# A change to a kernel

A Trainium2 kernel in Tile. Each change is traced through the code before it is run; then its result is given, and at the end why.

## The inputs

From the reference program:

~~~python
D_MODEL = 1024
BATCH = 1
SEQ = 1024
DEPTH = 4
DEC_BATCH = 8
DEC_SEQ = 4
PAST_LEN = 4096
PAGE_SIZE = 128
N_MIXERS = 3
N_LAYERS_A = (DEPTH + 2) // 3
N_LAYERS_B = (DEPTH + 1) // 3
N_LAYERS_C = DEPTH // 3
D_CONV = D_MODEL
CONV_A_WIDTH = 3
N_HEADS = 16
HEAD_DIM = D_MODEL // N_HEADS
N_KV = 2
HPG = N_HEADS // N_KV
D_ATT = N_HEADS * HEAD_DIM
CMP_BLOCK = 32
SLC_BLOCK = 64
CMP_PER_SLC = SLC_BLOCK // CMP_BLOCK
TOP_N = 16
N_LOCAL = 2
WINDOW = 512
Q_BLOCK = 32
NEG_INF = -1e30
FORCE = 1e9
D_RNN = D_MODEL
N_RG_BLOCKS = 4
RG_BLOCK = D_RNN // N_RG_BLOCKS
CONV_C_WIDTH = 4
RG_C = 8.0
ALPHA = (2 * DEPTH) ** 0.25
BETA = (8 * DEPTH) ** -0.25
LN_EPS = 1e-5
kernel_name = 'hybrid_conv_nsa_rglru_deepnorm_step'
~~~

The reference program's inputs, by name, type and shape:

~~~text
x_prompt: float32 [1, 1024, 1024]
x_sample: float32 [8, 4, 1024]
cache_nsa_kv: float32 [1, 320, 128, 4, 2, 64]
cache_nsa_win: float32 [1, 8, 512, 2, 2, 64]
state_conv_a: float32 [2, 8, 2, 1024]
state_lru_h: float32 [1, 8, 1024]
state_lru_conv: float32 [1, 8, 3, 1024]
page_table: int32 [8, 32]
ln_g: float32 [4, 1024]
ln_b: float32 [4, 1024]
a_w_in: float32 [2, 1024, 4096]
a_conv_w: float32 [2, 3, 1024]
a_w_out: float32 [2, 1024, 1024]
b_w_in: float32 [1, 1024, 2864]
b_w_cmp: float32 [1, 2, 32, 2, 64]
b_w_out: float32 [1, 1024, 1024]
c_w_in: float32 [1, 1024, 2048]
c_conv_w: float32 [1, 4, 1024]
c_conv_b: float32 [1, 1024]
c_w_a: float32 [1, 4, 256, 256]
c_b_a: float32 [1, 1024]
c_w_x: float32 [1, 4, 256, 256]
c_b_x: float32 [1, 1024]
c_lam: float32 [1, 1024]
c_w_out: float32 [1, 1024, 1024]
~~~

## The kernel

This version passes the check below. Parts that the changes do not touch are left out, as marked.

~~~python
from contextlib import ExitStack
import numpy as np
import concourse.bass as bass
import concourse.tile as tile
from concourse import mybir
F32 = mybir.dt.float32
F32R = mybir.dt.float32r
I32 = mybir.dt.int32
AF = mybir.ActivationFunctionType
ALU = mybir.AluOpType
AX = mybir.AxisListType
PSUM = bass.MemoryType.PSUM
DRAM = bass.MemoryType.DRAM
P = 128
D = 1024
NCH = 8
TP = 1024
TS = 32
T = TP + TS
TC = 352
# ... lines 21 to 24 left out
BIG = 1e33
LNW = 2112
def shape_constants():
    f = np.float32
    p = np.arange(P)[:, None]
    out = {}
    a = np.arange(1024)[None] - 896
    posm = np.where(a <= p, a - p, -BIG).astype(f)
    w = np.arange(640)[None] - 512
# ... lines 34 to 40 stand in the diff
    r = np.arange(P)
    s, g, t, h = r // 64, r // 32 % 2, r // 8 % 4, r % 8
    slope = (f(2.0) ** (f(-8.0) * (np.arange(1, 17).astype(f)) / f(16))).astype(f)
    srow = slope[g * 8 + h][:, None]
    n = np.arange(128)[None]
    tt = t[:, None]
    out["srow"] = srow
    out["cb"] = (srow * (PAST + tt - (32 * n + 31)).astype(f)).astype(f)
# ... lines 49 to 53 left out
    for pr in range(4):
        kb, kt = np.arange(TS) // 4, np.arange(TS) % 4
# ... lines 56 to 63 left out
    for pr in range(4):
# ... lines 65 to 68 left out
    cols, at = {}, 0
# ... lines 70 to 72 left out
    return np.ascontiguousarray(np.concatenate(list(out.values()), 1).astype(f)), cols
CST, COLS = shape_constants()
SLOPES = (np.float32(2.0) ** (np.float32(-8.0) * (np.arange(1, 17).astype(np.float32)) / np.float32(16))).astype(np.float32)
R_G, R_B, R_CA, R_CC, R_CB, R_BA, R_BX, R_LAM, R_SA, R_SC, R_H = 0, 4, 8, 14, 18, 19, 20, 21, 22, 54, 78
NROWS = 86
class Trunk:
    def __init__(self, ctx, tc, io):
        self.ctx, self.tc, self.nc, self.io = ctx, tc, tc.nc, io
    def pool(self, name, bufs, stack=None, **kw):
        return (stack or self.ctx).enter_context(self.tc.tile_pool(name=name, bufs=bufs, **kw))
# ... lines 83 to 91 stand in the diff
        from concourse.masks import make_identity
        make_identity(nc, self.idf)
        self.ones_m = self.cp.tile([P, P], F32, name="ones_m")
# ... lines 95 to 107 stand in the diff
        return self.ws.tile([P, w], dt, name="ws", tag="ws")
    def ct(self, w=512, dt=F32):
        return self.cc.tile([P, w], dt, name="c", tag="c")
    def cst(self, name, dst):
        a, b = COLS[name]
        self.nc.sync.dma_start(dst, self.io["cst"][:, a:b])
    def params(self, pm):
        nc, io = self.nc, self.io
        self.PT = self.cp.tile([P, NCH, NROWS], F32, name="PT")
        st = self.wsl()
# ... lines 118 to 127 left out
            ps = pm.tile([P, 4, P], F32, name="aux", tag="aux")
# ... lines 129 to 132 left out
    def par(self, c, r):
        return self.PT[:, c, r:r + 1]
    def split(self, hi, lo, src, eng_hi="act", eng_lo="dve"):
        nc = self.nc
        if eng_hi == "act":
            nc.scalar.copy(hi, src)
        else:
            nc.vector.tensor_copy(hi, src)
        e = nc.vector if eng_lo == "dve" else nc.gpsimd
        e.tensor_sub(lo, src, hi.bitcast(F32))
    def get_w(self, key, fn):
        if key not in self.pre:
            self.pre[key] = fn()
        return self.pre.pop(key)
# ... lines 147 to 167 stand in the diff
        return pm.tile([P, 512], F32, name="mm", tag="mm")
    def aux(self, pm, dt=F32):
        return pm.tile([P, 512], dt, name="aux", tag="aux")
    def load_x(self, pm):
        nc, io = self.nc, self.io
        X = [self.view2(self.xt()) for _ in range(NCH)]
        toks = [(i * P, P) for i in range(8)] + [(TP, TS)]
        tiles = []
        for i, (t0, n) in enumerate(toks):
# ... lines 177 to 183 left out
        for grp in (toks[0:3], toks[3:6], toks[6:9]):
# ... lines 185 to 191 left out
    def out_phase(self, pm, wsrc, U, X, ln, lp, res=None, spill=None, final=None, nxt=()):
# ... lines 193 to 198 left out
        W = {}
        order = [(c, j) for c in range(5) for j in range(3)] + [(c, j) for j in range(3) for c in (5, 6, 7)]
        PIECES = ((0, 0), (P, 0), (224, 32))
        def norm(j):
# ... lines 203 to 220 left out
            for q, v in ((0, rs), (1, nb)):
                bp = self.aux(pm)
# ... lines 223 to 230 left out
            for c in range(NCH):
                d = self.ct(TC)
                xh, xl = X[c][:, 0, sl], X[c][:, 1, sl]
                nc.gpsimd.tensor_add(d, xh.bitcast(F32), xl.bitcast(F32))
                nc.vector.tensor_mul(d, d, RB[0])
                nc.vector.tensor_add(d, d, RB[1])
                nc.scalar.activation(d, d, AF.Identity, bias=self.par(c, R_B + ln), scale=self.par(c, R_G + ln))
                if spill is not None:
                    nc.sync.dma_start(spill[c][:, sl], d)
                if final is not None:
# ... lines 241 to 246 stand in the diff
                if c == NCH - 1:
                    self.fetch(nxt)
            sl = slice(j * TC, (j + 1) * TC)
            ps = self.mm(pm)[:, 0:TC]
            self.dense(ps, W[c], U, j)
            y = self.ct(TC)
            xh, xl = X[c][:, 0, sl], X[c][:, 1, sl]
            x = self.ct(TC)
            if res is None:
                nc.gpsimd.tensor_add(x, xh.bitcast(F32), xl.bitcast(F32))
# ... lines 257 to 286 left out
    def layer_a(self, pm, a, X, lp, side=None):
        nc, io = self.nc, self.io
        stt = nc.vector.scalar_tensor_tensor
        win = io["a_w_in"][a]
# ... lines 291 to 345 left out
        win = self.io["a_w_in"][a]
# ... lines 347 to 351 left out
        x, n, r, e, f, c, m, acc = (t[:, i] for i in range(8))
        ts = nc.vector.tensor_scalar
        tt = nc.vector.tensor_tensor
        stt = nc.vector.scalar_tensor_tensor
        ts(out=m, in0=lam, scalar1=-1.0, scalar2=0.0, op0=ALU.mult, op1=ALU.max)
        stt(out=x, in0=lam, scalar=-1.0, in1=lam, op0=ALU.mult, op1=ALU.max)
        ts(out=x, in0=x, scalar1=87.0, scalar2=0.0, op0=ALU.min, op1=ALU.add)
        magic = 12582912.0
        ts(out=n, in0=x, scalar1=1.4426950408889634, scalar2=magic, op0=ALU.mult, op1=ALU.add)
        ts(out=n, in0=n, scalar1=-magic, scalar2=0.0, op0=ALU.add, op1=ALU.add)
        stt(out=r, in0=n, scalar=-0.693359375, in1=x, op0=ALU.mult, op1=ALU.add)
        stt(out=r, in0=n, scalar=2.12194440e-4, in1=r, op0=ALU.mult, op1=ALU.add)
        ts(out=e, in0=r, scalar1=1.0 / 40320, scalar2=-1.0 / 5040, op0=ALU.mult, op1=ALU.add)
# ... lines 365 to 372 left out
        ts(out=f, in0=e, scalar1=2.0, scalar2=0.0, op0=ALU.add, op1=ALU.add)
# ... lines 374 to 376 left out
        ts(out=acc, in0=c, scalar1=1.0 / 17, scalar2=1.0 / 15, op0=ALU.mult, op1=ALU.add)
# ... lines 378 to 381 left out
        ts(out=m, in0=m, scalar1=2.0, scalar2=0.0, op0=ALU.mult, op1=ALU.add)
# ... lines 383 to 385 left out
        ts(out=hb[:, 0], in0=self.PT[:, :, R_BA], scalar1=0.5, scalar2=0.0, op0=ALU.mult, op1=ALU.add)
        ts(out=hb[:, 1], in0=self.PT[:, :, R_BX], scalar1=0.5, scalar2=0.0, op0=ALU.mult, op1=ALU.add)
        return sp, hb
    def layer_c(self, pm, X, lp):
        nc, io = self.nc, self.io
        stt = nc.vector.scalar_tensor_tensor
        win = io["c_w_in"][0]
# ... lines 393 to 494 left out
        prev = None
# ... lines 496 to 506 left out
        win = self.io["c_w_in"][0]
        return [(("c", c), lambda c=c: self.load_w(win[:, c * P:(c + 1) * P])) for c in (0, 1)]
    def make_final(self, pm):
        nc, io = self.nc, self.io
        yp = io["o_y_prompt"][0]
        ys = io["o_y_sample"].rearrange("b t f -> (b t) f")
        state = {}
# ... lines 514 to 533 left out
        nc, io = self.nc, self.io
# ... lines 535 to 537 left out
        src = io["page_table"].rearrange("b p -> p b")
# ... lines 539 to 550 left out
    def compress_part(self, b0):
        nc, io = self.nc, self.io
        acc = self.wsl(1024).rearrange("p (b f) -> p b f", b=4)
        for jg in range(8):
# ... lines 555 to 558 left out
            for b in range(b0, b0 + 4):
                G = self.big()[:, 0:2048]
# ... lines 561 to 573 left out
                yield
        nc.sync.dma_start(self.kcd[:, b0:b0 + 4], acc)
    def kv_weights(self, half, k2):
        nc = self.nc
        c0, nw = D + 384 * half, 384 + 48 * half
        pool, tag = (self.wp, "w") if k2 < 3 else (self.bp, "big")
        w = pool.tile([P, LNW], F32R, name=tag, tag=tag)[:, 0:4 * nw].rearrange("p (a k f) -> p a k f", a=2, k=2)
        st = self.wsl(2 * nw).rearrange("p (k f) -> p k f", k=2)
        nc.sync.dma_start(st, self.io["b_w_in"][0][k2 * 256:(k2 + 1) * 256, c0:c0 + nw].rearrange("(k p) f -> p k f", p=P))
# ... lines 583 to 608 stand in the diff
        win_p = io["o_nsa_win_prompt"][0, 0].rearrange("t c g d -> t (c g d)")
        win_s = io["o_nsa_win_sample"][0].rearrange("b t c g d -> b t (c g d)")
        nc.sync.dma_start(win_s[:, 0:508, :], io["cache_nsa_win"][0].rearrange("b t c g d -> b t (c g d)")[:, 4:512, :])
# ... lines 612 to 623 stand in the diff
            if half == 0:
                pc = self.aux(pm)[0:32, 0:256]
            for g4 in range(3):
                tts = range(4 * g4, min(4 * g4 + 4, 9))
                kn = []
                for tt in tts:
                    t0 = tt * P if tt < 8 else T - P
                    ps = self.mm(pm)[:, 0:nw]
                    n = 0
                    for k in range(NCH):
                        xh, xl = X[k][:, 0, t0:t0 + P], X[k][:, 1, t0:t0 + P]
# ... lines 635 to 639 left out
                    kv = self.ct(nw)
# ... lines 641 to 676 left out
                br = half
# ... lines 678 to 681 left out
                if g4 < 2:
                    put_k(br, ps, off + g4 * 512, 512)
                else:
                    self.split(KN[:, br, 0], KN[:, br, 1], ps[:, 96:128], "act", "dve")
            if half == 0:
                kc = self.ct(256)
                nc.vector.tensor_copy(kc[0:32], pc)
                v = kc[0:32, P:256].rearrange("p (g d) -> p g d", g=2)
                self.split(VC[:, :, 0:64], VC[:, :, 64:128], v, "dve", "dve")
# ... lines 691 to 725 stand in the diff
            kh, kl = ks[s]
# ... lines 727 to 738 stand in the diff
        self.cst("sel", sel)
        gm = bs.tile([32, 48], F32, name="gm")
        nc.vector.tensor_copy(gm, B["GS"][96:128])
        GR = bs.tile([P, 4, 3], F32, name="GR")
        ps = self.aux(pm)
        for pr in range(4):
            nc.tensor.matmul(ps[:, pr * 48:(pr + 1) * 48], sel[0:32, pr * P:(pr + 1) * P], gm, start=True, stop=True)
        gt = self.ct(192)
        gt4 = gt.rearrange("p (r b h) -> p r b h", r=4, b=3)
        for pr in range(4):
# ... lines 749 to 756 stand in the diff
            for h in range(16):
                g, hh, r0 = h // 8, h % 8, 64 * (h % 2)
                src = q2[r0:r0 + 64, a, h // 2].rearrange("p (r s t) -> p r s t", r=4, s=2)
                for s in range(2):
                    dst = QB[64 * g:64 * g + 64, a].rearrange("p (r s) m -> p r s m", s=2)[:, :, s]
                    dst = dst[:, :, 64 * s + 32 * g + hh:64 * s + 32 * g + 32:8]
                    eng = nc.vector.tensor_copy if h % 2 else nc.scalar.copy
                    eng(dst, src[:, :, s])
            yield
# ... lines 766 to 770 left out
        PC, DM = pcd[:, 0], pcd[:, 1]
        st = bs.tile([P, 4, 24], F32, name="dst")
        for pr in range(4):
# ... lines 774 to 778 left out
            kk = self.ct(512, F32R).rearrange("p (a n) -> p a n", a=2)
# ... lines 780 to 782 left out
            pcm, t = PC[:, pr], st[:, pr]
# ... lines 784 to 789 left out
            nc.tensor.matmul(ps[:, 0:P], gs, pcm, start=True, stop=True)
            sc = self.ct(512)
            nc.vector.tensor_reduce(out=sc[:, 0:64], in_=ps[:, 0:P].rearrange("p (n q) -> p n q", q=2), axis=AX.X, op=ALU.add)
            nc.vector.memset(sc[:, 0:1], 1e9)
            nc.vector.memset(sc[:, 63:65], 1e9)
            nc.vector.max(out=t[:, 8:16], in_=sc[:, 0:65])
            nc.vector.match_replace(out=sc[:, 128:193], in_to_replace=t[:, 8:16], in_values=sc[:, 0:65], imm_value=-1.0)
            nc.vector.max(out=t[:, 16:24], in_=sc[:, 128:193])
            nc.vector.match_replace(out=sc[:, 256:321], in_to_replace=t[:, 16:24], in_values=sc[:, 128:193], imm_value=-1.0)
# ... lines 799 to 808 stand in the diff
        st = bs.tile([P, 32], F32, name="st", tag="st", bufs=2)
        SN = bs.tile([P, 96], F32, name="SN", tag="SN", bufs=2)
        ntm = SN[:, 64:96]
        a = COLS["ntm"][0] + 32 * pr
        nc.sync.dma_start(ntm, io["cst"][:, a:a + 32])
        def keys(srcs):
            k = self.wp.tile([P, LNW], F32R, name="w", tag="w")[:, 0:2048].rearrange("p (s a n) -> p s a n", s=2, a=2)
            for s in range(2):
                tp = self.aux(pm)
# ... lines 818 to 821 left out
        S = [self.xt(F32)[:, 0:2048].rearrange("p (g f) -> p g f", g=4) for _ in range(2)]
        for br in range(2):
# ... lines 824 to 831 left out
        ks = keys([[wr[:, s, i, 0:P] for i in range(4)] for s in range(2)])
        wb = self.ct(512)
        self.cst("wb", wb)
        ps = self.mm(pm)
        self.scores(ps, QB, ks, pr, 512)
        SW = self.ct(512)
# ... lines 838 to 847 left out
                nc.gpsimd.tensor_scalar(bj[:, i], Dc["DM"][:, pr], -float(4 * jg + i), Dc["srow"], op0=ALU.add, op1=ALU.mult)
# ... lines 849 to 861 left out
        ex(SW, SW, AF.Exp, bias=mw, scale=-1.0, accum_out=st[:, 16:17])
# ... lines 863 to 873 left out
        out.update(S=S, SN=SN, SW=SW, wr=wr)
        yield
    def decode_values(self, pm, B, bs, pr, A, OS):
        nc, Dc = self.nc, self.Dc
        VN = B["VN"]
        S, SN, SW, wr = A["S"], A["SN"], A["SW"], A["wr"]
        fold = bs.tile([P, 64], F32, name="fold", tag="fold", bufs=1)
        self.cst("fold", fold)
        O = [pm.tile([P, 512], F32, name="oo", tag="oo")[:, 0:256] for _ in range(2)]
        cnt = [0, 0]
        total = 32 + 1 + 4 + 2
        def pv(ws, vs, n=P):
            k = len(ws)
            tp = self.aux(pm)
            for i, w in enumerate(ws):
                nc.tensor.transpose(tp[0:n, i * P:(i + 1) * P], w, self.idf)
            pt = self.wsl(1024, F32R)[:, 0:k * 256].rearrange("p (i s a r) -> p i s a r", i=k, s=2, a=2)
            src = tp[0:n, 0:k * P].rearrange("p (i s r) -> p i s r", i=k, s=2)
            nc.scalar.copy(pt[0:n, :, :, 0, :], src)
            nc.vector.tensor_sub(pt[0:n, :, :, 1, :], src, pt[0:n, :, :, 0, :].bitcast(F32))
            for i in range(k):
                for s in range(2):
                    nc.tensor.matmul(O[s], pt[0:n, i, s].rearrange("p a r -> p (a r)"), vs[s][i], start=cnt[s] == 0, stop=cnt[s] == total - 1)
                    cnt[s] += 1
# ... lines 898 to 909 left out
        for br in range(2):
# ... lines 911 to 928 left out
        ps = self.aux(pm)
        for s in range(2):
            nc.tensor.matmul(ps[:, s * 64:(s + 1) * 64], os_[:, s, 0:P], fold, start=True, stop=True)
        for g in range(2):
            for par in range(2):
                for s in range(2):
                    b = 2 * pr + s
                    src = ps[64 * g:64 * g + 64, s * 64 + 32 * g:s * 64 + 32 * g + 32].rearrange("p (t h) -> p t h", t=4)[:, :, par::2]
                    dst = OS[64 * par:64 * par + 64, 4 * g:4 * g + 4, 4 * b:4 * b + 4].rearrange("p c t -> p t c")
                    nc.vector.tensor_copy(dst, src)
        yield
    def decode(self, pm, B, bs, OS):
        prev = None
        for pr in range(5):
            A = {}
            sg = self.decode_scores(pm, B, bs, pr, A) if pr < 4 else iter(())
            vg = self.decode_values(pm, B, bs, pr - 1, prev, OS) if prev is not None else iter(())
            while True:
                a, b = next(sg, 0), next(vg, 0)
# ... lines 948 to 1008 stand in the diff
            nc.vector.reciprocal(st[:, 6:9], st[:, 3:6])
# ... lines 1010 to 1025 stand in the diff
                while i < len(grp):
                    ty, kb, qi = grp[i]
                    two = i + 1 < len(grp) and grp[i + 1][:2] == (ty, kb)
# ... lines 1029 to 1043 stand in the diff
                    S = Ss[qi]
                    if ty == 0:
                        src = S[:, 0:P]
                    elif ty == 1:
                        src = S[:, 32 + kb * P:32 + (kb + 1) * P]
                    else:
                        o = 1056 + kb * P - max(0, (i0 + qi + 1) * P - 640)
                        src = S[:, o:o + P]
                    nc.tensor.transpose(tp[:, b * P:(b + 1) * P], src, self.idf)
                H, L = self.ct(512, F32R), self.ct(512, F32R)
# ... lines 1054 to 1147 stand in the diff
    def tile(self, shape, dtype, name, tag):
        return self.pool.tile(shape, dtype, name=name, tag=tag, bufs=self.bufs[tag])
def trunk(ctx, tc, io, layers="ABCA"):
    k = Trunk(ctx, tc, io)
    k.setup()
    def banks(stack, name):
        return Banks(k.pool(name, 1, stack, space=PSUM), {"mm": 5, "aux": 3})
# ... lines 1155 to 1160 stand in the diff
        pm = banks(c1, "pm_0")
        X = k.load_x(pm)
        k.params(pm)
        side = None
        if "B" in layers:
            k.cache_setup()
            side = k.compress_part(0)
        if layers[0] == "A":
            U = k.layer_a(pm, 0, X, lp, side)
            for _ in side or ():
                pass
            last = layers == "A"
            k.out_phase(pm, io["a_w_out"][0], U, X, 0, lp, final=k.make_final(pm) if last else None,
                        spill=xd if "B" in layers else None, nxt=k.first_b() if "B" in layers else ())
# ... lines 1175 to 1179 left out
    if "B" in layers:
        with ExitStack() as c1:
# ... lines 1182 to 1184 left out
            X = [k.view2(k.xt()) for _ in range(NCH)]
            last = fin == "B"
# ... lines 1187 to 1202 left out
        pm = banks(c1, "pm_3")
# ... lines 1204 to 1213 left out
def kernel(**inputs):
# ... lines 1215 to 1217 left out
    arrays, io = {}, {}
    for name in _INS:
        a = np.ascontiguousarray(inputs[name])
        arrays[f"in_{name}"] = a
        io[name] = nc.dram_tensor(f"in_{name}", a.shape, mybir.dt.from_np(a.dtype), kind="ExternalInput").ap()
    arrays["in_cst"] = CST
    io["cst"] = nc.dram_tensor("in_cst", CST.shape, F32, kind="ExternalInput").ap()
    for name, shape in _OUTS:
        io["o_" + name] = nc.dram_tensor(f"out_{name}", shape, F32, kind="ExternalOutput").ap()
# ... lines 1227 to 1231 left out
~~~

## The check

Each version is built for the chip and then run in the instruction-level simulator with its race detector on. The run must end, and the outputs must be finite and agree with the reference within bounds. A version can fail by a data race, a semaphore race, a deadlock, NaN or inf, wrong values, a read of memory that it has not written, or a refusal by the build. The simulator fills memory that was never written with NaN and refuses most reads of bytes that still belong to an earlier tile. Tile gives a tile its slot at its first write; tiles of one tag take their slots in the order in which the code first writes them, while other ready work may be reordered; a deadlock over slots is found when the kernel is built. The race detector takes semaphore waits and drains, with what follows from them, as order. Queue order serves between TensorE's matmuls and transposes, except in the row-tile case below; on another engine it does not order a compute instruction's write after an earlier compute instruction's read, whatever the distance. It also counts as data races, when nothing orders them, two engines on one PSUM bank and 32-partition quadrant, reads included; two matmuls from different row tiles of one tiling mode into one bank and quadrant; and two Pool instructions in which different Q7 cores both read or both write the same 16 partitions, the cores being counted from each operand's start partition. A wait on an engine's compute instruction covers its earlier compute instructions. Most reads of SBUF or PSUM bytes last written under another tensor's name are refused, padding included.

## Change 1, to the kernel above

~~~diff
--- before.py
+++ after.py
@@ -34,7 +34,7 @@
     posw = np.where((w <= p) & (p - w < 512), w - p, -BIG).astype(f)
     c = 32 * (np.arange(60)[None] - 28) + 31
     posc = np.where(c <= p, c - p, -BIG).astype(f)
-    out["posm"] = np.concatenate([posc, posm, posw], 1)
+    out["posm"] = -np.concatenate([posc, posm, posw], 1)
     out["eb"] = (np.arange(60)[None] == 28 + p // 32).astype(f)
     out["m31"] = (p >= 31).astype(f)
     out["idxb"] = ((p % 4) * 8 + np.arange(8)[None]).astype(f)
@@ -83,9 +83,8 @@
     def setup(self):
         nc = self.nc
         self.cp = self.pool("const", 1)
-        self.xp = self.pool("x", 8)
         self.wp = self.pool("w", 3)
-        self.bp = self.pool("big", 9)
+        self.bp = self.pool("big", 17)
         self.dp = self.pool("scratch", 1, space=DRAM)
         self.pre = {}
         self.idf = self.cp.tile([P, P], F32, name="idf")
@@ -95,13 +94,13 @@
         nc.vector.memset(self.ones_m, 1.0 / D)
     def work(self, stack, nws, ncc):
         self.nwork = getattr(self, "nwork", 0) + 1
-        self.ws = self.pool(f"ws{self.nwork}", nws, stack)
+        self.ws = self.pool(f"ws{self.nwork}", nws, stack) if nws else None
         self.cc = self.pool(f"c{self.nwork}", ncc, stack)
     def small(self, stack):
         self.nsmall = getattr(self, "nsmall", 0) + 1
         return self.pool(f"l{self.nsmall}", 1, stack)
     def xt(self, dt=F32R, w=LNW):
-        return self.xp.tile([P, w], dt, name="x", tag="x")
+        return self.bp.tile([P, w], dt, name="x", tag="big")
     def big(self, dt=F32, w=LNW):
         return self.bp.tile([P, w], dt, name="big", tag="big")
     def wsl(self, w=1088, dt=F32):
@@ -147,21 +146,32 @@
     def fetch(self, items):
         for key, fn in items:
             self.pre[key] = fn()
-    def load_w(self, src, lo="dve"):
+    def load_w(self, src, lo="dve", small=False):
         nc = self.nc
+        if small:
+            w = self.wp.tile([P, LNW], F32R, name="w", tag="w")[:, 0:2048].rearrange("p (a k f) -> p a k f", a=2, k=8)
+            for i in range(2):
+                st = self.ct(512).rearrange("p (k f) -> p k f", k=4)
+                nc.sync.dma_start(st, src[512 * i:512 * i + 512].rearrange("(k p) f -> p k f", p=P))
+                self.split(w[:, 0, 4 * i:4 * i + 4], w[:, 1, 4 * i:4 * i + 4], st, "act", lo)
+            return w
         st = self.wsl(1024).rearrange("p (k f) -> p k f", k=8)
         nc.sync.dma_start(st, src.rearrange("(k p) f -> p k f", p=P))
         w = self.wp.tile([P, LNW], F32R, name="w", tag="w")[:, 0:2048].rearrange("p (a k f) -> p a k f", a=2, k=8)
         self.split(w[:, 0], w[:, 1], st, "act", lo)
         return w
-    def dense(self, ps, w, X, j, last=None):
-        nc = self.nc
+    def dense(self, ps, w, X, j):
+        for _ in self.dense_steps(ps, w, X, slice(j * TC, (j + 1) * TC)):
+            pass
+    def dense_steps(self, ps, w, X, sl):
         n = 0
         for k in range(NCH):
-            xh, xl = X[k][:, 0, j * TC:(j + 1) * TC], X[k][:, 1, j * TC:(j + 1) * TC]
+            xh, xl = X[k][:, 0, sl], X[k][:, 1, sl]
             for a, b in ((w[:, 0, k], xh), (w[:, 0, k], xl), (w[:, 1, k], xh)):
-                nc.tensor.matmul(ps, a, b, start=n == 0, stop=n == 23)
+                self.nc.tensor.matmul(ps, a, b, start=n == 0, stop=n == 23)
                 n += 1
+            if k % 2:
+                yield
     def view2(self, t):
         return t[:, 0:2 * T].rearrange("p (a n) -> p a n", a=2)
     def mm(self, pm):
@@ -241,6 +251,8 @@
                     final(c, j, d)
                 else:
                     self.split(xh, xl, d, "act", "pool" if c % 4 == 0 else "dve")
+                    if spill is not None:
+                        nc.sync.dma_start(self.xs[c][:, :, sl].bitcast(F32), X[c][:, :, sl].bitcast(F32))
         for c, j in order:
             if c not in W:
                 W[c] = self.get_w((ln, "out", c), lambda: self.load_w(wsrc[:, c * P:(c + 1) * P]))
@@ -583,26 +595,53 @@
         self.split(w[:, 0], w[:, 1], st, "act", "dve")
         return w
     def first_b(self):
-        return [(("kv", 0, k2), lambda k2=k2: self.kv_weights(0, k2)) for k2 in range(3)]
-    def b_project(self, pm, X, bs, side):
+        win = self.io["b_w_in"][0]
+        return [(("q", c), lambda c=c: self.load_w(win[:, c * P:(c + 1) * P])) for c in range(3)]
+    def q_stack(self, q, ps, c, sl, n):
+        nc = self.nc
+        g = c // 4
+        rh, rl = slice(64 * g, 64 * g + 64), slice(64 - 64 * g, 128 - 64 * g)
+        for hl in range(2):
+            sc = -0.125 / float(SLOPES[2 * c + hl])
+            src = ps[64 * hl:64 * hl + 64, 0:n]
+            nc.scalar.activation(q[rh, hl, sl], src, AF.Copy, scale=sc)
+            nc.vector.scalar_tensor_tensor(out=q[rl, hl, sl], in0=src, scalar=sc, in1=q[rh, hl, sl].bitcast(F32), op0=ALU.mult, op1=ALU.subtract)
+    def q_tile(self):
+        return self.big(F32R)[:, 0:2048].rearrange("p (a n) -> p a n", a=2)
+    def b_queries(self, pm, X, bs):
+        nc = self.nc
+        win = self.io["b_w_in"][0]
+        QS = bs.tile([P, NCH, TS], F32, name="QS")
+        q0 = self.q_tile()
+        for c in range(NCH):
+            W = self.get_w(("q", c), lambda: self.load_w(win[:, c * P:(c + 1) * P]))
+            for j in range(3) if c == 0 else (3,):
+                ps = self.mm(pm)[:, 0:TC]
+                if j < 3:
+                    self.dense(ps, W, X, j)
+                    self.q_stack(q0, ps, 0, slice(j * TC, min((j + 1) * TC, TP)), TC if j < 2 else 320)
+                else:
+                    for _ in self.dense_steps(ps[:, 320:352], W, X, slice(TP, T)):
+                        pass
+                if j >= 2:
+                    nc.vector.tensor_scalar(out=QS[:, c], in0=ps[:, 320:352], scalar1=-0.125, scalar2=None, op0=ALU.mult)
+        return QS, q0
+    def b_project(self, pm, X, bs, ds, side):
         nc, io = self.nc, self.io
-        win = io["b_w_in"][0]
-        K = {}
-        for br in range(2):
-            for g in range(2):
-                K[br, g] = self.view2(self.big(F32R))
+        K = [self.big(F32R).rearrange("p (g n) -> p g n", g=2) for _ in range(2)]
+        KL = self.big(F32R).rearrange("p (b n) -> p b n", b=2)
         V = [self.big(F32R)[:, 0:2048].rearrange("p (g t f) -> p g t f", g=2, t=8) for _ in range(2)]
         VC = bs.tile([32, 2, P], F32R, name="VC")
-        KN = bs.tile([P, 2, 2, TS], F32R, name="KN")
-        VN = bs.tile([32, 2, 2, P], F32R, name="VN")
+        KN = ds.tile([P, 2, 2, TS], F32R, name="KN")
+        VN = ds.tile([32, 2, 2, P], F32R, name="VN")
         G = bs.tile([P, 8, 48], F32, name="G")
-        GS = bs.tile([P, 48], F32, name="GSm")
+        GS = ds.tile([P, 48], F32, name="GSm")
         wcm = self.ct(256)
         for q in range(4):
             nc.sync.dma_start(wcm[32 * q:32 * q + 32].rearrange("j (c f) -> j c f", c=2), io["b_w_cmp"][0].rearrange("c j g d -> j c (g d)"))
-        eb = bs.tile([P, 60], F32, name="eb")
+        eb = ds.tile([P, 60], F32, name="eb")
         self.cst("eb", eb)
-        m31 = bs.tile([P, 1], F32, name="m31")
+        m31 = ds.tile([P, 1], F32, name="m31")
         self.cst("m31", m31)
         rows_p = io["o_nsa_rows_prompt"][0, 0].rearrange("t c g d -> t (c g d)")
         rows_s = io["o_nsa_rows_sample"][0].rearrange("b t c g d -> (b t) (c g d)")
@@ -612,12 +651,12 @@
         def put_k(br, ps, g0, n):
             off = 32 if br == 0 else 0
             for g in range(2):
-                kd = K[br, g]
+                kd = K[br]
                 r0, r1 = slice(64 * g, 64 * g + 64), slice(64 - 64 * g, 128 - 64 * g)
                 sl = slice(g0, g0 + n)
-                nc.scalar.copy(kd[r0, 0, sl], ps[r0, 0:n])
-                nc.scalar.copy(kd[r1, 0, sl], ps[r0, 0:n])
-                nc.vector.tensor_sub(kd[0:64, 1, sl], ps[r0, 0:n], kd[r0, 0, sl].bitcast(F32))
+                nc.scalar.copy(kd[r0, g, sl], ps[r0, 0:n])
+                nc.scalar.copy(kd[r1, g, sl], ps[r0, 0:n])
+                nc.vector.tensor_sub(KL[r0, br, sl], ps[r0, 0:n], kd[r0, g, sl].bitcast(F32))
         for half in range(2):
             nw = 384 + 48 * half
             Wk = [self.get_w(("kv", half, k2), lambda: self.kv_weights(half, k2)) for k2 in range(4)]
@@ -691,35 +730,7 @@
                 ps = self.aux(pm)
                 nc.tensor.transpose(ps[:, 0:32], kc[0:32, 0:P], self.idf[0:32, 0:32])
                 put_k(0, ps, 0, 32)
-        qd = self.dp.tile([NCH, P, TP], F32, name="qd")
-        QS = bs.tile([P, NCH, TS], F32, name="QS")
-        for c in range(NCH):
-            W = self.load_w(win[:, c * P:(c + 1) * P])
-            next(side, None)
-            for j in range(3):
-                ps = self.mm(pm)[:, 0:TC]
-                self.dense(ps, W, X, j)
-                n = TC if j < 2 else 320
-                q = self.ct(TC)
-                nc.scalar.activation(q[:, 0:n], ps[:, 0:n], AF.Copy, scale=-0.125)
-                nc.sync.dma_start(qd[c][:, j * TC:j * TC + n], q[:, 0:n])
-                if j == 2:
-                    nc.vector.tensor_scalar(out=QS[:, c], in0=ps[:, 320:352], scalar1=-0.125, scalar2=None, op0=ALU.mult)
-        return dict(K=K, V=V, VC=VC, KN=KN, VN=VN, G=G, GS=GS, QS=QS, qd=qd)
-    def b_gate_path(self, pm, X, zd):
-        nc = self.nc
-        win = self.io["b_w_in"][0]
-        for c in range(NCH):
-            W = self.load_w(win[:, 1840 + c * P:1840 + (c + 1) * P])
-            for j in range(3):
-                sl = slice(j * TC, (j + 1) * TC)
-                ps = self.mm(pm)[:, 0:TC]
-                self.dense(ps, W, X, j)
-                th = self.ct(TC)
-                nc.scalar.activation(th, ps, AF.Tanh, scale=0.5)
-                nc.vector.scalar_tensor_tensor(out=th, in0=th, scalar=1.0, in1=ps, op0=ALU.add, op1=ALU.mult)
-                nc.sync.dma_start(zd[c][:, sl], th)
-                yield
+        return dict(K=K, KL=KL, V=V, VC=VC, KN=KN, VN=VN, G=G, GS=GS)
     def scores(self, ps, QB, ks, pr, n):
         m = 0
         for s in range(2):
@@ -727,12 +738,8 @@
             for a, k in ((0, kh), (0, kl), (1, kh)):
                 self.nc.tensor.matmul(ps[:, 0:n], QB[:, a, 2 * pr + s], k, start=m == 0, stop=m == 5)
                 m += 1
-    def decode_prepare(self, pm, B, bs):
-        nc, io = self.nc, self.io
-        ts = nc.vector.tensor_scalar
-        Dc = {}
-        srow = bs.tile([P, 1], F32, name="srow")
-        self.cst("srow", srow)
+    def decode_gates(self, pm, B, bs):
+        nc = self.nc
         ghm = bs.tile([P, 16], F32, name="ghm")
         self.cst("ghm", ghm)
         sel = self.ct(512)
@@ -749,8 +756,17 @@
             nc.vector.tensor_tensor(out=gt4[:, pr], in0=ps[:, pr * 48:(pr + 1) * 48].rearrange("p (b h) -> p b h", b=3),
                                     in1=ghm.unsqueeze(1).to_broadcast([P, 3, 16]), op=ALU.mult)
         nc.vector.tensor_reduce(out=GR, in_=gt4, axis=AX.X, op=ALU.add)
+        self.Dc["GR"] = GR
+        for pr in range(4):
+            pcm = self.Dc["PC"][:, pr]
+            nc.gpsimd.tensor_scalar(pcm, pcm, GR[:, pr, 0:1], 1.0, op0=ALU.mult, op1=ALU.mult)
+    def decode_prepare(self, pm, QS, bs):
+        nc, io = self.nc, self.io
+        ts = nc.vector.tensor_scalar
+        srow = bs.tile([P, 1], F32, name="srow")
+        self.cst("srow", srow)
         q2 = self.ct(512, F32R).rearrange("p (a c n) -> p a c n", a=2, c=NCH)
-        self.split(q2[:, 0], q2[:, 1], B["QS"], "dve", "dve")
+        self.split(q2[:, 0], q2[:, 1], QS, "dve", "dve")
         QB = self.big(F32R)[:, 0:2048].rearrange("p (a b m) -> p a b m", a=2, b=NB)
         nc.gpsimd.memset(QB.bitcast(F32), 0.0)
         for a in range(2):
@@ -799,10 +815,8 @@
             ts(out=sc[:, 384:448], in0=sc[:, 256:320], scalar1=0.0, scalar2=BIG, op0=ALU.is_ge, op1=ALU.mult)
             nc.vector.tensor_tensor(out=DM[:, pr].rearrange("p (n q) -> p n q", q=2), in0=di.rearrange("p (n q) -> p n q", q=2),
                                     in1=sc[:, 384:448].unsqueeze(2).to_broadcast([P, 64, 2]), op=ALU.add)
-            nc.gpsimd.tensor_scalar(pcm, pcm, GR[:, pr, 0:1], 1.0, op0=ALU.mult, op1=ALU.mult)
             yield
-        Dc.update(GR=GR, QB=QB, PC=PC, DM=DM, srow=srow)
-        self.Dc = Dc
+        self.Dc = dict(QB=QB, PC=PC, DM=DM, srow=srow)
     def decode_scores(self, pm, B, bs, pr, out):
         nc, io, Dc = self.nc, self.io, self.Dc
         QB, GR, KN = Dc["QB"], Dc["GR"], B["KN"]
@@ -948,61 +962,71 @@
                 if a == 0 and b == 0:
                     break
             prev = A
-    def prompt_attention(self, ctx, B, OS, zd, ud, bs):
+    def prompt_attention(self, ctx, B, X, q0, OS, ud, bs):
         nc = self.nc
-        K, V, VC, G = B["K"], B["V"], B["VC"], B["G"]
+        K, KL, V, VC, G = B["K"], B["KL"], B["V"], B["VC"], B["G"]
+        win = self.io["b_w_in"][0]
         psS = self.pool("psS", 2, ctx, space=PSUM)
-        psT = self.pool("psT", 3, ctx, space=PSUM)
+        psT = self.pool("psT", 2, ctx, space=PSUM)
         psO = self.pool("psO", 1, ctx, space=PSUM)
-        posm = self.big()
-        posm = posm[:, 0:1724]
+        psD = self.pool("psD", 1, ctx, space=PSUM)
+        zd = self.dp.tile([NCH, P, T], F32, name="zd")
+        pp = self.pool("att", 1, ctx)
+        posm = self.big()[:, 0:1724]
         self.cst("posm", posm)
         C0, S0, W0 = 0, 60, 60 + 1024
-        def smax(h, hl, q, bias, i, S):
-            g = h // 8
-            ks, kw = K[0, g], K[1, g]
+        ring = [self.big(), self.wp.tile([P, LNW], F32, name="w", tag="w")]
+        ring += [pp.tile([P, 1696], F32, name=f"pr{i}") for i in range(NRING - 2)]
+        NR = len(ring)
+        Q = {0: q0}
+        def smax(h, i, S):
+            g, hl = h // 8, h % 2
+            kr = slice(64 * g, 64 * g + 64)
+            q = Q[h // 2]
             n = (i + 1) * P
             W = min(n, 640)
             w0 = n - W
-            qs, qh = q[:, hl, i * P:(i + 1) * P], q[0:64, hl, i * P:(i + 1) * P]
-            def mm(o, k, a, b):
-                nc.tensor.matmul(o, qs, k[:, 0, a:b], start=True, stop=False)
-                nc.tensor.matmul(o, qh, k[0:64, 1, a:b], start=False, stop=True)
+            qs, qh = q[:, hl, i * P:(i + 1) * P], q[kr, hl, i * P:(i + 1) * P]
+            sl = float(SLOPES[h])
+            def mm(o, br, a, b):
+                nc.tensor.matmul(o, qs, K[br][:, g, a:b], start=True, stop=False)
+                nc.tensor.matmul(o, qh, KL[kr, br, a:b], start=False, stop=True)
             A = psS.tile([P, 2, 512], F32, name="A")
             wide = n + 32 > 512
             if not wide:
-                mm(A[:, 0, 0:n + 32], ks, 0, n + 32)
-                csl, ssl, bsl = A[:, 0, 0:32], A[:, 0, 32:32 + n], bias[:, S0 + 1024 - n:S0 + 1024]
+                mm(A[:, 0, 0:n + 32], 0, 0, n + 32)
+                csl, ssl, bsl = A[:, 0, 0:32], A[:, 0, 32:32 + n], posm[:, S0 + 1024 - n:S0 + 1024]
                 out = S[:, 32:32 + n]
             else:
                 w = n // 2
                 c0 = 32 if w + 32 <= 512 else 0
-                mm(A[:, 0, 0:c0 + w], ks, 32 - c0, 32 + w)
-                mm(A[:, 1, 0:w], ks, 32 + w, 32 + n)
+                mm(A[:, 0, 0:c0 + w], 0, 32 - c0, 32 + w)
+                mm(A[:, 1, 0:w], 0, 32 + w, 32 + n)
                 f = A.rearrange("p a b -> p (a b)")
                 ssl = f[:, c0:c0 + 2 * (512 - c0)].rearrange("p (a b) -> p a b", a=2)[:, :, 0:w]
                 csl = A[:, 0, 0:32]
-                bsl = bias[:, S0 + 1024 - n:S0 + 1024].rearrange("p (a b) -> p a b", a=2)
+                bsl = posm[:, S0 + 1024 - n:S0 + 1024].rearrange("p (a b) -> p a b", a=2)
                 out = S[:, 32:32 + n].rearrange("p (a b) -> p a b", a=2)
             yield
             Bq = psS.tile([P, 2, 512], F32, name="A")
             if W <= 512:
-                mm(Bq[:, 0, 0:W], kw, w0, n)
-                wsl, wbs, wout = Bq[:, 0, 0:W], bias[:, W0 + 640 - W:W0 + 640], S[:, 1056:1056 + W]
+                mm(Bq[:, 0, 0:W], 1, w0, n)
+                wsl, wbs, wout = Bq[:, 0, 0:W], posm[:, W0 + 640 - W:W0 + 640], S[:, 1056:1056 + W]
             else:
-                mm(Bq[:, 0, 0:320], kw, w0, w0 + 320)
-                mm(Bq[:, 1, 0:320], kw, w0 + 320, n)
-                wsl, wbs, wout = Bq[:, :, 0:320], bias[:, W0:W0 + 640].rearrange("p (a b) -> p a b", a=2), S[:, 1056:1696].rearrange("p (a b) -> p a b", a=2)
+                mm(Bq[:, 0, 0:320], 1, w0, w0 + 320)
+                mm(Bq[:, 1, 0:320], 1, w0 + 320, n)
+                wsl, wbs, wout = Bq[:, :, 0:320], posm[:, W0:W0 + 640].rearrange("p (a b) -> p a b", a=2), S[:, 1056:1696].rearrange("p (a b) -> p a b", a=2)
             if wide and c0 == 0:
-                mm(Bq[:, 0, 320:352], ks, 0, 32)
+                mm(Bq[:, 0, 320:352], 0, 0, 32)
                 csl = Bq[:, 0, 320:352]
             yield
             st = bs.tile([P, 9], F32, name="ast", tag="ast", bufs=4)
             def ttr(o, a, b, k):
-                nc.vector.tensor_tensor_reduce(out=o, in0=a, in1=b, scale=1.0, scalar=3e38, op0=ALU.add, op1=ALU.min, accum_out=st[:, k:k + 1])
+                nc.vector.tensor_tensor_reduce(out=o, in0=a, in1=b, scale=sl, scalar=3e38, op0=ALU.add, op1=ALU.min, accum_out=st[:, k:k + 1])
             ttr(out, ssl, bsl, 1)
-            ttr(S[:, 0:32], csl, bias[:, C0 + 28 - 4 * i:C0 + 60 - 4 * i], 0)
+            ttr(S[:, 0:32], csl, posm[:, C0 + 28 - 4 * i:C0 + 60 - 4 * i], 0)
             ttr(wout, wsl, wbs, 2)
+            yield
             parts = ((1, 32, n), (0, 0, 32), (2, 1056, W))
             for k, a, m in parts:
                 nc.scalar.activation(S[:, a:a + m], S[:, a:a + m], AF.Exp, bias=st[:, k:k + 1], scale=-1.0, accum_out=st[:, 3 + k:4 + k])
@@ -1010,16 +1034,19 @@
             for k, a, m in parts:
                 nc.gpsimd.tensor_scalar(S[:, a:a + m], S[:, a:a + m], G[:, i, 16 * k + h:16 * k + h + 1], st[:, 6 + k:7 + k], op0=ALU.mult, op1=ALU.mult)
             yield
-        def pv(h, i0, Ss, OF):
-            g, par = h // 8, h % 2
-            O = psO.tile([P, 256], F32, name="O")
+        O2 = psO.tile([P, 2, 256], F32, name="O")
+        def pv_groups(i0):
             full = [(0, 0)] + [(1, kb) for kb in range(i0 + 1)] + [(2, kb) for kb in range(max(0, i0 - 3), i0 + 1)]
-            single = [(1, i0 + 1, 1), (2, i0 + 1, 1)] + ([(2, i0 - 4, 0)] if i0 >= 4 else [])
             slots = []
             for ty, kb in full:
                 slots += [(ty, kb, 0), (ty, kb, 1)]
-            slots += single
-            total = 2 * (len(full) + len(single))
+            slots += [(1, i0 + 1, 1), (2, i0 + 1, 1)] + ([(2, i0 - 4, 0)] if i0 >= 4 else [])
+            return slots, [slots[a:a + 4] for a in range(0, len(slots), 4)]
+        def pv(unit, h, i0, Ss, OF):
+            g, par = h // 8, h % 2
+            O = O2[:, unit % 2]
+            slots, groups = pv_groups(i0)
+            total = 2 * len({(ty, kb) for ty, kb, _ in slots})
             done = [0]
             def mm(grp, H, L):
                 i = 0
@@ -1029,15 +1056,14 @@
                     w = 2 if two else 1
                     kk = 32 if ty == 0 else P
                     v = VC[:, g] if ty == 0 else V[ty - 1][:, g, kb]
-                    q0 = 0 if two else qi
+                    o0 = 0 if two else qi
                     for M in (H, L):
-                        nc.tensor.matmul(O[:, q0 * P:(q0 + w) * P], v[0:kk], M[0:kk, i * P:(i + w) * P], start=done[0] == 0, stop=done[0] == total - 1,
+                        nc.tensor.matmul(O[:, o0 * P:(o0 + w) * P], v[0:kk], M[0:kk, i * P:(i + w) * P], start=done[0] == 0, stop=done[0] == total - 1,
                                          skip_group_check=True)
                         done[0] += 1
                     i += w
             queue = []
-            for a in range(0, len(slots), 4):
-                grp = slots[a:a + 4]
+            for grp in groups:
                 n = len(grp) * P
                 tp = psT.tile([P, 512], F32, name="T")
                 for b, (ty, kb, qi) in enumerate(grp):
@@ -1054,94 +1080,141 @@
                 nc.scalar.copy(H[:, 0:n], tp[:, 0:n])
                 nc.vector.tensor_sub(L[:, 0:n], tp[:, 0:n], H[:, 0:n].bitcast(F32))
                 queue.append((grp, H, L))
-                if len(queue) > 2:
+                if len(queue) > PVLAG:
                     mm(*queue.pop(0))
                 yield
             for x in queue:
                 mm(*x)
-            t1 = self.ct(256)
             rs = slice(64 * par, 64 * par + 64)
-            nc.scalar.copy(t1[0:64], O[64:128])
-            nc.vector.tensor_add(OF[rs, i0 * P:(i0 + 2) * P], O[0:64], t1[0:64])
+            nc.scalar.copy(OF[rs, 256:512], O[64:128])
+            nc.vector.tensor_add(OF[rs, 0:256], O[0:64], OF[rs, 256:512])
             yield
-        def finish(c, OF):
-            nc.vector.tensor_copy(OF[:, TP:T], OS[:, c])
-            z = self.wsl(T)
-            nc.sync.dma_start(z, zd[c])
-            nc.gpsimd.tensor_mul(OF, OF, z)
-            nc.sync.dma_start(ud[c], OF)
-        pend = []
-        steps = {0: 3, 2: 5, 4: 6, 6: 7}
-        def run_pv():
-            h, i0, Ss, OF = pend.pop(0)
-            yield from pv(h, i0, Ss, OF)
-            if h % 2 and i0 == 6:
-                finish(h // 2, OF)
-        for c in range(NCH):
-            qr = self.wp.tile([P, LNW], F32, name="w", tag="w")[:, 0:2048].rearrange("p (a n) -> p a n", a=2)
-            for hl in range(2):
-                for dup in range(2):
-                    nc.sync.dma_start(qr[64 * dup:64 * dup + 64, hl], B["qd"][c][64 * hl:64 * hl + 64, :])
-            q = self.wp.tile([P, LNW], F32R, name="w", tag="w")[:, 0:2048].rearrange("p (a n) -> p a n", a=2)
-            for hl in range(2):
-                nc.scalar.copy(q[:, hl], qr[:, hl])
-                nc.gpsimd.tensor_sub(q[64:128, hl], qr[64:128, hl], q[64:128, hl].bitcast(F32))
-            OF = self.xt(F32)[:, 0:T]
-            for hl in range(2):
-                h = 2 * c + hl
-                bias = self.big()[:, 0:1724]
-                nc.gpsimd.tensor_scalar(bias, posm, -float(SLOPES[h]), 1.0, op0=ALU.mult, op1=ALU.mult)
-                for i0 in (0, 2, 4, 6):
-                    Ss = [self.xt(F32)[:, 0:1696] for _ in range(2)]
-                    gens = [smax(h, hl, q, bias, i0 + k, Ss[k]) for k in range(2)]
-                    pend.append((h, i0, Ss, OF))
-                    pg = run_pv() if len(pend) > 2 else iter(())
-                    n = steps[(i0 + 4) % 8] + 1
-                    acc = 0.0
-                    for gen in gens:
-                        for _ in gen:
-                            acc += n / 6
-                            while acc >= 1:
-                                next(pg, None)
-                                acc -= 1
-                    for _ in pg:
-                        pass
-        while pend:
-            for _ in run_pv():
-                pass
+        def emit_u(c, t0, n, o, z):
+            nc.gpsimd.tensor_mul(o, o, z)
+            u = (self.ct(512, F32R) if n > TS else bs.tile([P, 64], F32R, name="us", tag="us", bufs=2)).rearrange("p (a n) -> p a n", a=2)
+            self.split(u[:, 0], u[:, 1], o, "act", "pool")
+            nc.sync.dma_start(ud[c][:, :, t0:t0 + n].bitcast(F32), u.bitcast(F32))
+        jobs = [("z", 0)] + [x for c in range(1, NCH) for x in (("q", c), ("z", c))]
+        Wn = {}
+        def weight(k):
+            if k < len(jobs) and k not in Wn:
+                ty, c = jobs[k]
+                Wn[k] = self.load_w(win[:, (1840 if ty == "z" else 0) + c * P:(1840 if ty == "z" else 0) + (c + 1) * P], "pool", small=True)
+        def projections():
+            for k, (ty, c) in enumerate(jobs):
+                weight(k)
+                weight(k + 1)
+                if ty == "q":
+                    Q[c] = self.q_tile()
+                for j in range(3):
+                    ps = psD.tile([P, 512], F32, name="D")[:, 0:TC]
+                    sl = slice(j * TC, (j + 1) * TC)
+                    for i, _ in enumerate(self.dense_steps(ps, Wn[k], X, sl)):
+                        if i == 3:
+                            if ty == "q":
+                                self.q_stack(Q[c], ps, c, slice(j * TC, min((j + 1) * TC, TP)), TC if j < 2 else 320)
+                            else:
+                                th = self.ct(TC)
+                                nc.scalar.activation(th, ps, AF.Tanh, scale=0.5)
+                                nc.vector.scalar_tensor_tensor(out=th, in0=th, scalar=1.0, in1=ps, op0=ALU.add, op1=ALU.mult)
+                                nc.sync.dma_start(zd[c][:, sl], th)
+                                if j == 2:
+                                    emit_u(c, TP, TS, OS[:, c], th[:, 320:352])
+                        yield
+                state["jobs"] = k + 1
+        state = {"jobs": 0, "acc": 0.0}
+        proj = projections()
+        def fill(x):
+            state["acc"] += x
+            while state["acc"] >= 1:
+                next(proj, None)
+                state["acc"] -= 1
+        def need(k):
+            while state["jobs"] < k:
+                next(proj)
+        units = [(2 * c + hl, i0) for c in range(NCH) for i0 in (0, 2, 4, 6) for hl in range(2)]
+        OFs = {}
+        def run_pv(k):
+            h, i0 = units[k]
+            if h % 2 == 0:
+                OFs[h // 2, i0] = self.ct(512)
+            OF = OFs[h // 2, i0]
+            yield from pv(k, h, i0, [ring[(2 * k + q) % NR][:, 0:1696] for q in range(2)], OF)
+            if h % 2:
+                c = h // 2
+                need(2 * c + 1)
+                z = self.ct(256)
+                nc.sync.dma_start(z, zd[c][:, i0 * P:(i0 + 2) * P])
+                emit_u(c, i0 * P, 256, OF[:, 0:256], z)
+        prev, pvg = None, iter(())
+        left = 0
+        for t in range(2 * len(units) + NR + 1):
+            k = (t - NR + 1) // 2
+            if (t - NR + 1) % 2 == 0 and 0 <= k < len(units):
+                pvg = run_pv(k)
+                left = len(pv_groups(units[k][1])[1]) + 1
+                half = left // 2
+            if t < 2 * len(units):
+                h, i0 = units[t // 2]
+                need(2 * (h // 2))
+                cur = smax(h, i0 + t % 2, ring[t % NR])
+                next(cur)
+            else:
+                cur = None
+            if prev is not None:
+                next(prev)
+            todo = half if left and (t - NR + 1) % 2 == 0 else left
+            a = (todo + 1) // 2
+            for _ in range(a):
+                next(pvg, None)
+                fill(FILL / 4)
+            if cur is not None:
+                next(cur)
+            fill(FILL / 2)
+            for _ in range(todo - a):
+                next(pvg, None)
+            left -= todo
+            if left <= 0:
+                for _ in pvg:
+                    pass
+            if cur is not None:
+                next(cur)
+            prev = cur
     def layer_b(self, X, stack, bs):
         nc = self.nc
-        zd = self.dp.tile([NCH, P, T], F32, name="zd")
-        ud = self.dp.tile([NCH, P, T], F32, name="ud")
+        ud = self.dp.tile([NCH, P, 2, T], F32R, name="ud")
         OS = bs.tile([P, NCH, TS], F32, name="OS")
         side = self.compress_part(4)
+        with ExitStack() as c1:
+            ds = self.small(c1)
+            with ExitStack() as c2:
+                self.work(c2, 3, 8)
+                pm = Banks(self.pool("pm_b", 1, c2, space=PSUM), {"mm": 5, "aux": 3})
+                QS, q0 = self.b_queries(pm, X, ds)
+                B = self.b_project(pm, X, bs, ds, side)
+                for _ in side:
+                    pass
+                for _ in self.decode_prepare(pm, QS, ds):
+                    pass
+                self.decode_gates(pm, B, ds)
+            with ExitStack() as c2:
+                self.work(c2, 4, 5)
+                pm = Banks(self.pool("pm_d", 1, c2, space=PSUM), {"mm": 2, "aux": 4, "oo": 2})
+                self.decode(pm, B, ds, OS)
+        X = [self.view2(self.xt()) for _ in range(NCH)]
+        for c in range(NCH):
+            nc.sync.dma_start(X[c].bitcast(F32), self.xs[c].bitcast(F32))
         with ExitStack() as c2:
-            self.work(c2, 3, 8)
-            pm = Banks(self.pool("pm_b", 1, c2, space=PSUM), {"mm": 5, "aux": 3})
-            B = self.b_project(pm, X, bs, side)
-            for _ in side:
-                pass
-            prep = self.decode_prepare(pm, B, bs)
-            for k, _ in enumerate(self.b_gate_path(pm, X, zd)):
-                next(prep, None)
-            for _ in prep:
-                pass
-        with ExitStack() as c2:
-            self.work(c2, 4, 5)
-            pm = Banks(self.pool("pm_d", 1, c2, space=PSUM), {"mm": 2, "aux": 4, "oo": 2})
-            self.decode(pm, B, bs, OS)
-        with ExitStack() as c2:
-            self.work(c2, 3, 8)
-            self.prompt_attention(c2, B, OS, zd, ud, bs)
+            self.work(c2, 0, 8)
+            self.prompt_attention(c2, B, X, q0, OS, ud, bs)
         self.work(stack, 3, 8)
         U = []
         for c in range(NCH):
-            st = self.wsl(T)
-            nc.sync.dma_start(st, ud[c])
             u = self.view2(self.big(F32R))
-            self.split(u[:, 0], u[:, 1], st, "act", "dve" if c % 2 else "pool")
+            nc.sync.dma_start(u.bitcast(F32), ud[c].bitcast(F32))
             U.append(u)
         return U
+NRING, PVLAG, FILL = 4, 1, 1.7
 class Banks:
     def __init__(self, pool, bufs):
         self.pool, self.bufs = pool, bufs
@@ -1155,6 +1228,7 @@
     done = len(layers)
     fin = layers[-1]
     xd = k.dp.tile([NCH, P, T], F32, name="xd")
+    k.xs = k.dp.tile([NCH, P, 2, T], F32R, name="xs")
     with ExitStack() as c1:
         lp = k.small(c1)
         k.work(c1, 5, 7)
~~~

### Trace

1. Hunks in order.
- `posm` is negated.
- The `x` pool (8) goes, `big` grows from 9 to 17, and `xt` takes tag `big`.
- `work` may leave `ws` as None.
- `load_w` gains `small`, staged in `ct`. `dense` becomes `dense_steps`, yielding four times.
- The norm also spills X hi/lo to `xs`.
- `first_b` prefetches q weights. `q_stack`, `q_tile` and `b_queries` are new.
- K becomes two tiles plus KL; decode tiles move to `ds`.
- The `qd` and `zd` passes go. `decode_gates` is split off, and the PC scaling moves there.
- `prompt_attention` gets a 4-deep ring, one O2 bank, `psD` and interleaved projections. `ud` is hi/lo.

2. Do signs and scales agree? Formerly bias = posm·(-slope) was added to -0.125·qk. Now `sc = -0.125 / SLOPES`, posm is negated, and `ttr` takes `scale=sl`: slope·(-0.125qk/slope - pos) gives the same value. Masked entries become +1e33·slope; in a row that has an unmasked entry, min ignores them and exp(-S+min) gives 0. The one dependence is that the scale applies to the output before the min. The Trainium skill does not say so; the operand naming supports it.

3. q and K halves. For g=1, `rh` is rows 64..127 (hi) and `rl` is 0..63 (lo). `put_k` copies K hi into both row halves and the lo part into `KL[r0, br]`. `mm` forms (qh+ql)·kh from 128 rows, then q[kr]·KL[kr] with kr=64..127, which is qh·kl. For g=0 the rows mirror. Columns: K is 2×1056 = 2112 = LNW, and branch 0 ends at 32+1024. It fits.

4. Operand legality. `q_stack` reads `src` in PSUM from partition 64·hl and `q[rh]` in SBUF from 64·g. The Trainium skill's vector-engine page restricts two SBUF inputs in different quadrants; here only one is SBUF. The `OF` add likewise has O in PSUM. Each has a single PSUM input.

5. Row tiles. The K=64 matmul now starts at row 64 for g=1, after a K=128 one into the same bank. These are different tiling modes on overlapping rows. Two 64-row tiles meet in one bank only at head 7→8, where the DVE reads of the old A tile stand between its matmuls and the reuse. No unordered pair is seen.

6. PSUM space: psS 2×2 banks, psT 2, psO 1 (2·256·4 = 2048 bytes), psD 1, so 8.
Can O2's two halves harm each other? Unit k+1's `start` clears the whole bank's written-bits, but unit k's matmuls all precede it on TensorE, and data is not cleared. The reads `O[64:128]` and `O[0:64]` are kept from next-unit matmuls by Tile's bank tracking within a tensor. `total`: i0=0 has keys (0,0),(1,0),(2,0),(1,1),(2,1), so 10 matmuls. Pairs sit at even slots, never split by groups of 4, so `done` reaches 10. i0=6 gives 12+3 keys, 30 matmuls. The first writes all 256 columns.

7. Ring reuse. smax(t) writes ring[t%4] in its third segment. pv(k) starts at t=2k+3 and reads rings 2k%4 and (2k+1)%4. At t=2k+4 ring[2k%4] is rewritten, but `left` is drained first, and only then does the final `next(cur)` run the ttr writes. S of step 2k+1 is normalised by `next(prev)` at 2k+2, before pv. Last unit 63 runs at t=129,130, inside range(133). The order holds, and Tile turns it into waits.

8. Pacing: can `next(proj)` in `need` exhaust the generator and raise StopIteration? There are 15 jobs × 12 yields = 180, so the 181st call ends it. Fill per t: i0=0 gives 1.275; i0=2 gives 1.275 and 1.7; i0=4 and 6 give 1.7. Per channel chunk that is 24.65 over 16 steps, plus 0.85·3 for t=0..2. At t=6 unit 1 calls need(1): fill gave 7, forced to 13, an offset of 6. need(2c+1) at t=16c+6 wants 24c+13 and has about 13+24.65c. For c=7 fill is 2.55+172.55+5.1 = 180.2, floor 180, plus 6 = 186, so `fill` with its default already ended it and jobs=15. need(14) at t=112 wants 169 and has about 176. No raise.

9. Slots of tag `big` in attention: X 8, K 2, KL 1, V 2, q0 1, posm 1, ring[0] 1, so 16, plus Q[1] = 17. Q[c+1] needs Q[c-1] back. It is created near call 24c+13, about t=16c+6 and at most a few steps sooner as the lead grows; Q[c-1] is last read at t=16c-1. No inversion, hence no cycle. In projection: X 8, q0, K 2, KL, V 2 = 14, plus the fourth kv weight and one G, 16; QB then fits. In decode the old X is dead, so two S pairs fit. X is reloaded from `xs` only afterwards. Layer A keeps X 8 + U 8 + G 1 = 17 as before.

10. Tag `w`: weights 0 and 1 are first written during t=0's fill, ring[1] at t=1, weight 2 at call 13 or later. Two slots rotate, and weight k+1 waits only for job k-1's dense, already issued. Tag `c` (8): OF 1, two H/L pairs 4, then weight stages, th, z, u. Each stage waits only on earlier work, so none is held by a later one. `wsl` is not called while `ws` is None.

11. First writes. `xs` gets every chunk c and every j in the norm after the split; X is reloaded whole. `zd[c]` is complete by `need(2c+1)` before its z read. `ud` receives 4×256 tokens plus 32 from `emit_u(c, TP, TS, ...)`. OF rows 0..63 come from the even head, 64..127 from the odd, before the multiply. QS comes from columns 320:352 for c=0 j=2 and for j=3. Bitcasts on both sides avoid a cast on the sync queue.

12. Moved decode work. PC is scaled by GR after all `gs` matmuls read it unscaled, as before, and before `decode`. `compress_part` is drained before `decode_prepare`. KN, VN and GS live in `ds` until decode closes. Whether the omitted lines of `decode_prepare` name B cannot be seen.

13. Space in attention: big 143616, w 25344, att 13568, c 16384, together 198912. Constants idf, ones and PT add 3776, `pt`, `ptf`, `ix`, `idf8` and `idx8` 608; VC, G, OS, ast, us and stat about 4640: 207936 against about 212,800 bytes. The old third phase held 12672 of ws instead of att's 13568, plus all decode tiles now in `ds`, so this phase shrinks.

14. Pool instructions added (`emit_u`, weight lo) have all operands at partition 0, so cores match. Weighing: no certain fault is found. The riskiest access is the ring rewrite at t=2k+4, closed by `for _ in pvg` before the last `next(cur)`; next are the row-64 matmuls and the exact 17 slots. The forecast is a pass.

Verdict before the run: it passes the check (chance of passing: 77 in 100).

### Result

The version passed the check.

## Why change 1 passed

A near version deadlocked:

~~~text
DeadlockException: Deadlock detected!
Tile w_4843 (needed by I-4844, InstTensorCopy from kernel.py::137) is waiting for a slot of tag 'w' (without tag= or offset=, a tile's tag is its name) of pool 'w' (bufs=3); all of that tag's slots are held by w_4231, w_4236, w_4241.
Tile ws_4996 (needed by I-4997, InstDMACopy from kernel.py::159) is waiting for a slot of tag 'ws' (without tag= or offset=, a tile's tag is its name) of pool 'ws2' (bufs=3); all of that tag's slots are held by ws_4841, ws_4934, ws_4965.
[cut]
~~~

From that version to this one:

~~~diff
--- before.py
+++ after.py
@@ -596,5 +596,6 @@
         return w
     def first_b(self):
-        return [(("kv", 0, k2), lambda k2=k2: self.kv_weights(0, k2)) for k2 in range(3)]
+        win = self.io["b_w_in"][0]
+        return [(("q", c), lambda c=c: self.load_w(win[:, c * P:(c + 1) * P])) for c in range(3)]
     def q_stack(self, q, ps, c, sl, n):
         nc = self.nc
~~~

Layer B now projects queries before keys and values: `b_queries` takes its weights with `self.get_w(("q", c), ...)` before `b_project` asks for any `("kv", half, k2)`. The place most easily broken is the prefetch that layer A's `out_phase` issues through `self.fetch(nxt)` once it has its last weight, `c == NCH - 1`. Pool `w` has three slots, so three prefetched weights fill it.

The passing `first_b` prefetches `("q", c)` for c = 0, 1, 2. Those are the first three consumed, so each slot frees as `b_queries` advances, and kv weights are first written after the query weights.

The near version prefetched three kv weights (`k2 < 3` puts them in `self.wp`). Their readers come in `b_project`, behind all the queries. `get_w(("q", 0), ...)` then had to load a fourth tile of tag `w`. The message shows `w_4843` waiting in `InstTensorCopy` while `w_4231, w_4236, w_4241` hold every slot; these are likely the three kv weights. The `ws` entry is likely the consequence: stages already loaded cannot be split until a `w` slot comes free.

The message shows only that the slots are held; that a slot is released only after every access to its tile is Tile's own rule. Before the change the kv prefetch was safe because `b_project` consumed it before loading query weights. The deadlock is found while building, so no program reaches a chip.

The trace in hindsight. The forecast was right, but the deciding place was never checked. Step 1 notes "`first_b` prefetches q weights"; step 9 counts only `big` in projection, and step 10 follows tag `w` only inside attention.

Step 10 is false in "weights 0 and 1 are first written during t=0's fill": at t=0 only `fill(FILL / 2)` adds 0.85, below 1. The first call comes at t=1 (1.7), still before ring[1] is written. The slot order it concludes stands.

Step 2 rested on operand naming for `scale=sl`, and step 12 on left-out lines of `decode_prepare`; the pass settles both for the simulator. The call counts of step 8 recount correctly.

To carry over. When a change reorders which consumer runs first, check that tiles prefetched into a shared tag are the first ones consumed there; three prefetched tiles in a three-slot pool leave nothing for an earlier consumer.
